# A change to a kernel

A Trainium2 kernel in raw Bass. Each change is traced through the code before it is run; then its result is given, and at the end why.

## The inputs

From the reference program:

~~~python
D_MODEL = 1024
BATCH = 1
SEQ = 512
DEPTH = 2
GRID_W = 64
Q_BLOCK = 128
ROPE_THETA = 10000.0
EPS = 1e-6
GQA_HEADS = 8
GQA_KV_HEADS = 2
GQA_GROUP = GQA_HEADS // GQA_KV_HEADS
GQA_HEAD_DIM = 64
GQA_WIDTH = GQA_HEADS * GQA_HEAD_DIM
GQA_KV_WIDTH = GQA_KV_HEADS * GQA_HEAD_DIM
MLA_HEADS = 8
MLA_Q_RANK = 256
MLA_KV_RANK = 128
MLA_NOPE_DIM = 64
MLA_ROPE_DIM = 32
MLA_V_DIM = 64
MLA_QK_DIM = MLA_NOPE_DIM + MLA_ROPE_DIM
MLA_WIDTH = MLA_HEADS * MLA_V_DIM
MIX_WIDTH = GQA_WIDTH + MLA_WIDTH
IN_SIZES = (GQA_WIDTH, GQA_KV_WIDTH, GQA_KV_WIDTH, MLA_Q_RANK, MLA_KV_RANK + MLA_ROPE_DIM)
IN_WIDTH = sum(IN_SIZES)
IN_OFFSETS = tuple(int(v) for v in np.cumsum(IN_SIZES)[:-1])
MEM_TOKENS = 256
MEM_HEADS = 4
MEM_HEAD_DIM = 128
MEM_WIDTH = MEM_HEADS * MEM_HEAD_DIM
N_EXPERTS = 16
EXPERT_FF = 512
EC_CAPACITY_FACTOR = 2
CTX_LEN = 256
N_GROUPS = 4
GROUP_W = D_MODEL // N_GROUPS
HEAD_DIM = 64
N_HEADS = GROUP_W // HEAD_DIM
NA_WIN_ROWS = 8
NA_WIN_COLS = 16
def setup_inputs(seed=0):
    out = dict(first_inputs(seed))
    for name, value in second_inputs(seed + 1).items():
        if name != "x":
            out[name + "_2"] = value
    return out
def setup_inputs(seed=0):
    import zlib
    import numpy as np
    out = dict(_drawn_inputs(seed))
    spreads = {}
    factors = {'gqa_q_norm': 3.982,
     'gqa_k_norm': 3.686,
     'mla_q_norm': 3.524,
     'out_norm_gqa': 2.927,
     'out_norm_mla': 3.155,
     'ln_mem': 8.0,
     'ln_mem_kv': 8.0,
     'ln_ffn': 3.695,
     'ln_final': 2.809,
     'norm1_g_2': 7.996,
     'norm2_g_2': 4.569,
     'na_rpb_2': 41.251,
     'sgu_ln_g_2': 8.0,
     'sgu_ln_b_2': 8.0,
     'sgu_b_2': 8.0,
     'diff_lq1_2': 8.0,
     'diff_lk1_2': 8.0,
     'diff_lq2_2': 8.0,
     'diff_lk2_2': 8.0,
     'diff_subln_g_2': 64.0,
     'final_g_2': 9.061}
    for name, (base, spread) in spreads.items():
        noise = np.random.default_rng([zlib.crc32(name.encode()), seed]).standard_normal(out[name].shape)
        drawn = base * np.exp(spread * noise) if base else spread * noise
        out[name] = __import__('jax').numpy.asarray(drawn.astype(out[name].dtype))
    for name, factor in factors.items():
        out[name] = (out[name] * factor).astype(out[name].dtype)
    return out
~~~

## The kernel

This version passes the check below. Parts that the changes do not touch are left out, as marked.

~~~python
import math
from contextlib import ExitStack
import numpy as np
import concourse.bass as bass
from concourse import mybir
from concourse.alu_op_type import AluOpType as ALU
F32 = mybir.dt.float32
F32R = mybir.dt.float32r
ACT = mybir.ActivationFunctionType
AX = mybir.AxisListType.X
ADD, MUL, SUB, MAX = ALU.add, ALU.mult, ALU.subtract, ALU.max
P = 128
D = 1024
KD = D // P
T = 512
# ... lines 16 to 18 left out
EPS = 1e-6
# ... lines 20 to 62 left out
MATS = ["ident", "one", "one1024", "one512", "one256", "one128", "head64", "rot_gqa", "rot_diff", "before"]
def constants():
# ... lines 65 to 80 left out
    mats = np.stack([m[n] for n in MATS], 1).reshape(P, -1)
# ... lines 82 to 167 left out
        self.known, self.sems, self.at = known, sems, {}
    def put(self, key, value):
        assert key not in self.at, key
        self.at[key] = value
    def after(self, key):
        sem, value = self.known[key] if self.known is not None else ("tensor_step", 1)
        return self.sems[sem], value
class Done:
    def __init__(self, steps, name):
        self.steps, self.name, self.count = steps, name, 0
# ... lines 178 to 188 left out
class Ring:
    def __init__(self, steps, name, slots):
        self.steps, self.name, self.slots, self.n, self.owner, self.former = steps, name, slots, 0, {}, None
    def take(self, key):
        slot = self.n % len(self.slots)
        self.n += 1
        self.former = self.free(self.owner[slot]) if slot in self.owner else None
        self.owner[slot] = key
        self.steps.put(("slot", self.name, key), slot)
        return self.slots[slot]
    def take_pair(self, key):
        self.n += self.n % 2
        slot = self.n % len(self.slots)
        self.n += 2
        formers = [self.free(self.owner[i]) for i in (slot, slot + 1) if i in self.owner]
        self.owner[slot] = self.owner[slot + 1] = key
        self.steps.put(("slot", self.name, key), slot)
        return self.pairs[slot // 2], formers
    def get(self, key):
        known = self.steps.known
        return self.slots[0 if known is None else known[("slot", self.name, key)]]
    def get_pair(self, key):
        known = self.steps.known
        return self.pairs[0 if known is None else known[("slot", self.name, key)] // 2]
    def free(self, key):
        return ("free", self.name, key)
def build(nc, A, known):
    ctx = ExitStack()
    with ctx:
        def sem(name):
            return ctx.enter_context(nc.semaphore(name))
        tensor_step, vector_step, scalar_step, pool_step = (sem(n) for n in ENGINES)
        sems = dict(zip(ENGINES, (tensor_step, vector_step, scalar_step, pool_step)))
        st = Steps(known, sems)
        after = st.after
# ... lines 224 to 238 left out
        def sb(name, n, dtype=F32, stack=ctx):
            return stack.enter_context(nc.sbuf_tensor(name, [P, n], dtype))
        mats = sb("mats", len(MATS) * P)
# ... lines 242 to 244 left out
        X = sb("x", KD * T)[:, :].rearrange("p (k t) -> p k t", k=KD)
# ... lines 246 to 252 left out
        def rounded(name, at, n):
            with ExitStack() as place:
                if at:
                    sb(f"below_{name}", at, stack=place)
                return sb(name, n, F32R, stack=place)
# ... lines 258 to 261 left out
        def mat(name, k=P, m=P):
            i = MATS.index(name) * P
            return mats[0:k, i:i + m]
# ... lines 265 to 268 left out
        def v1(name, l=None, k=0, rows=P):
            c = V1[name if l is None else (name, l)] + k
            return vec1[0:rows, c:c + 1]
        class Carve:
            def __init__(self, at=0):
                self.at = at
            def __call__(self, *dims):
                n = int(np.prod(dims))
                self.at += n
                assert self.at <= ARENA, (self.at, ARENA)
                return self.shaped(arena[:, self.at - n:self.at], dims)
            def shaped(self, a, dims):
                if len(dims) == 2:
                    a = a.rearrange("p (a b) -> p a b", a=dims[0])
                elif len(dims) == 3:
                    a = a.rearrange("p (a b c) -> p a b c", a=dims[0], b=dims[1])
                return a
            def rounded(self, name, *dims):
                at = self.at
                self(*dims)
                return self.shaped(rounded(name, at, self.at - at)[:, :], dims)
            def ring(self, name, n, *dims):
                return Ring(st, name, [self(*dims) for _ in range(n)])
        PB = Ring(st, "PB", banks[0:6])
        PB.pairs = [p[:, :] for p in pairs[0:3]]
        PO = Ring(st, "PO", banks[6:8])
        W = Ring(st, "W", [w[:, :] for w in weights])
# ... lines 296 to 298 left out
        def packed(key, name, lead, i, *dims):
            at, n = BLOCKS[name][i]
            src = A[name]
            for z in lead:
                src = src[z]
# ... lines 304 to 388 left out
        WF = lambda key: ("free", "W", key)
# ... lines 390 to 445 left out
        def common(c, tag, sq=3, sums=1):
# ... lines 447 to 460 left out
        def paired(c, tag, nk, p_slots, t_slots, spread=None):
# ... lines 462 to 465 left out
        B = {}
        for l in range(L):
            t = f".mix{l}"
            c = Carve()
            b = dict(TAB=c(4, T), H=c(KD, T))
            b["HL"] = Carve(4 * T).rounded(f"mix_low{l}", KD, T)
            b["HH"] = Carve(26 * T).rounded(f"mix_high{l}", KD, T)
            b["OH"] = Carve(12 * T).rounded(f"out_high_g{l}", 4, T), Carve(26 * T).rounded(f"out_high_m{l}", 4, T)
            b["H5R"], b["L5R"] = c.rounded(f"gqa_high{l}", 5, T), c.rounded(f"gqa_low{l}", 5, T)
            b.update(VG=c(TB, P), CQ=c(2, T), CKV=c(T), QM=c.ring("QM" + t, 4, T), KM=c.ring("KM" + t, 4, T), VM=c(TB, 512), KR=c(T),
# ... lines 476 to 482 stand in the diff
            b = dict(V=c(2, 512), KT=c(4, CT), H=c(KD, T), QT=c(4, T), MR=c(KD, CT), MNH=c.rounded(f"mem_high{l}", KD, CT))
            b.update(HL=Carve(4 * T).rounded(f"mem_tokens_low{l}", KD, T), MNL=Carve(16 * T).rounded(f"mem_low{l}", KD, CT))
            c = Carve(26 * T)
            b.update(HH=c.rounded(f"mem_tokens_high{l}", KD, T), O=c(4, T), OH=c.rounded(f"mem_out_high{l}", 4, T),
                     OL=Carve(34 * T).rounded(f"mem_out_low{l}", 4, T))
            b.update(common(c, t))
            b.update(paired(c, t, CT, 4, (6,)))
            B["mem", l] = b
# ... lines 491 to 497 stand in the diff
            b["XI"] = c.ring("XI" + t, 2, KD, 2 * P)
            b["OT"] = Ring(st, "OT" + t, [c.rounded(f"one_hot_turned{l}_{i}", T) for i in range(2)])
            b["YH"], b["YL"] = c.rounded(f"expert_high{l}", D), c.rounded(f"expert_low{l}", D)
            b["AFP"] = c.rounded(f"share_parts{l}", TB, EXPERTS, 2)
            b.update(TH=c.ring("TH" + t, 1, T), HH=c.ring("HH" + t, 1, T), HT=c.ring("HT" + t, 1, 4, P), AF=c(TB, EXPERTS), EX=c(TB, EXPERTS),
# ... lines 503 to 517 left out
        for l in range(L):
            c = Carve(base2)
            H = c(KD, T + CT)
# ... lines 521 to 573 left out
        VM_AT = 4
# ... lines 575 to 593 left out
        small = {key: small_sem(key) for key in [("mats",), ("vec1",), ("vec2",), ("ctx",)]
                 + [("xin", i) for i in range(4)] + [("tab1", l) for l in range(L)] + [("mem", l) for l in range(L)] + [("iota", l) for l in range(L)]
                 + [("mask", l) for l in range(L)] + [("tab2", l) for l in range(L)]}
# ... lines 597 to 632 left out
        def _(eng):
# ... lines 634 to 640 left out
            def weight_parts(key, ready="split"):
                assert key in slot_of and key not in used, key
                used.append(key)
                eng.wait_ge(*after((ready, key)))
                return [as_dims(a, dims_of[key]) for a in parts_of(key)]
# ... lines 646 to 671 left out
            def halves(parts, j, ks=range(KD)):
                return [(parts[0][:, k, P * j:P * j + P], parts[1][:, k, P * j:P * j + P]) for k in ks]
            def tile3(key, lhs, rhs, n=T, free=(), needs=()):
                o = PB.take(key)[:, 0:n]
                if PB.former:
                    eng.wait_ge(*after(PB.former))
                for k, ((ah, al), (bh, bl)) in enumerate(zip(lhs, rhs)):
                    if needs:
                        eng.wait_ge(*after(needs[k]))
                    mm(o, ah, bh, k == 0, False)
                    mm(o, ah, bl, False, False)
                    i = mm(o, al, bh, False, k == len(lhs) - 1)
                i.then_inc(*done(("out", key), *free))
            mm = lambda o, a, b, first=True, last=True: eng.matmul(o, a, b, start=first, stop=last, skip_group_check=True)
# ... lines 686 to 696 left out
            def norm_sum(tag, S, k, nk, ones, n=T, ring=PO):
                first = summed_first(tag)
                if k < first - 1:
                    return
                if first and k == first - 1:
                    eng.wait_ge(*after(("summed", tag)))
                    ring.take(("ms", tag))
                    if ring.former:
                        eng.wait_ge(*after(ring.former))
                    mm(ring.get(("ms", tag))[:, 0:n], mat(ones), S["AC"].get(tag)[:, 0:n], True, first == nk).then_inc(*done(S["AC"].free(tag), *((("out", ("ms", tag)),) if first == nk else ())))
                    return
                eng.wait_ge(*after(("sq", tag, k)))
                if k == 0:
                    ring.take(("ms", tag))
                    if ring.former:
                        eng.wait_ge(*after(ring.former))
                o = ring.get(("ms", tag))
                i = mm(o[:, 0:n], mat(ones), squares_of(tag, S).get((tag, k))[:, 0:n], k == 0, k == nk - 1)
                i.then_inc(*done(squares_of(tag, S).free((tag, k)), *((("out", ("ms", tag)),) if k == nk - 1 else ())))
            def ada(l, q, k, ring):
# ... lines 717 to 725 left out
                i.then_inc(*done(WF(("ada", l, q, k)), *((("out", ("ada", l, q)),) if k == KD - 1 else ())))
# ... lines 727 to 734 left out
            def entry_sums(tag, S):
                first = summed_first(tag)
                ring = squares_of(tag, S)
                o = PO.take(("ms", tag))
                if PO.former:
                    eng.wait_ge(*after(PO.former))
                for k in range(first, KD - 1):
                    eng.wait_ge(*after(("sq", tag, k)))
                    mm(o, mat("one1024"), ring.get((tag, k)), k == first, False).then_inc(*done(ring.free((tag, k))))
                eng.wait_ge(*after(("summed", tag)))
# ... lines 745 to 750 stand in the diff
            def turn(u, S, blocks, ready="p"):
                eng.wait_ge(*after((ready, u)))
# ... lines 753 to 813 left out
                    for u in turns[1:] if late else []:
                        turn(u, S, blocks(u), "e")
# ... lines 816 to 823 stand in the diff
                    key = ("w_in", l, t // 2)
                    w = wcur[0] = weight_parts(key) if t % 2 == 0 else wcur[0]
# ... lines 826 to 855 stand in the diff
                    eng.wait_ge(*after(("low", l, 1 + j)))
                    o = [take_bank(("S", u)) for u in heads_of(pu)]
# ... lines 858 to 864 left out
                def mla_prep(h):
# ... lines 866 to 868 left out
                    eng.wait_ge(*after(("cqn", l)))
# ... lines 870 to 874 left out
                def mla_score(pu):
                    _, _, j, q = pu
                    for u in heads_of(pu):
                        h = 2 * j + u[4]
                        eng.wait_ge(*after(("qmr", l, h)))
                        tile(("S", u), [S["QM"].get((l, h))[0:QK, q * P:q * P + P]], [S["KM"].get((l, h))[0:QK, :]],
# ... lines 881 to 891 stand in the diff
                        if c == 0:
                            eng.wait_ge(*after(("ckvn", l)))
# ... lines 894 to 906 left out
                nxt = ("mem", l)
# ... lines 908 to 919 left out
                for m in range(4):
                    if m % 2 == 0:
                        w = weight_parts(("w_mkv", l, m // 2))
                    tile3(("mk", l, m), halves(w, m % 2), MP, CT,
                          needs=[("mnl", l, k) for k in range(KD)] if m == 0 else (), free=(WF(("w_mkv", l, m // 2)),) if m % 2 else ())
# ... lines 925 to 933 left out
                HP = [(S["HH"][:, k, :], S["HL"][:, k, :]) for k in range(KD)]
# ... lines 935 to 943 left out
                    tile(("S", pu + (0,)), [S["QT"][:, j, q * P:q * P + P]], [S["KT"][:, j, :]], n=CT)
# ... lines 945 to 977 left out
                H = S["H"]
# ... lines 979 to 1071 left out
                def down(p):
                    eng.wait_ge(*after(("htc", l, p)))
                    h = S["HT"].get((l, p))
                    for ch in range(2):
# ... lines 1076 to 1082 left out
                        i.then_inc(*done(("out", ("y", l, p, ch)), *[WF(("w_down", l, p, ch, hf)) for hf in range(2)], *((S["HT"].free((l, p)),) if ch else ())))
# ... lines 1084 to 1090 left out
                nxt, NS = (("n1x", 0), B["four", 0]) if l else (("mix", 1), S)
# ... lines 1092 to 1107 left out
                    for k in range(3):
                        ada(0, 0, k, PO)
                scatter(PAIRS - 1)
# ... lines 1111 to 1117 stand in the diff
                    if n == 1 or l == 0:
                        norm_sum((f"n{n}c", l), S, k, KD, "one1024", CT)
            for l in range(L):
                S = B["four", l]
                H = S["H"]
# ... lines 1123 to 1366 left out
                for n, (kind, s, i) in enumerate(ff_chunks()):
# ... lines 1368 to 1374 left out
                    if kind == "ff1" and s == 0:
                        XP, CP = [[(S["HH"][:, k, cols], S["HL"][:, k, cols]) for k in range(KD)] for cols in (slice(0, T), slice(T, T + CT))]
                        ms = range(2 * i, 2 * i + 2)
                        if i == 0:
                            first = wh, wl
                            joint3([("f1", l, 0, m) for m in ms], [halves(first, m) for m in ms], XP, [range(KD)], T, [("hh", ("n2x", l), k) for k in range(KD)],
                                   [("h2", ("n2x", l), k) for k in range(KD)], [(), () if both else (WF(key),)],
                                   between=(lambda: norm_sums(("n2c", l), S, range(KD - 2, KD), KD, "one1024", CT)) if both else None, paired=True)
# ... lines 1383 to 1399 left out
                    else:
                        hid = S["HID"].get((l, s))
                        for m in range(4 * i, 4 * i + 4):
                            c = slice(P * (m % 4), P * (m % 4) + P)
                            for part, cols, N, tag in parts:
# ... lines 1405 to 1407 left out
                                tile3(("f2" + part, l, s, m), [(wh[:, k, c], wl[:, k, c]) for k in range(4)],
                                      [(hid[:, k, cols], hid[:, 4 + k, cols]) for k in range(4)], N,
                                      free=((WF(key),) if end else ()) + ((S["HID"].free((l, s)),) if end and i else ()),
                                      needs=[("hid", l, s, k) for k in range(4)] if m == 0 else ())
# ... lines 1412 to 1425 left out
        def _(eng):
# ... lines 1427 to 1429 left out
            eps = lambda rows=P: v1("eps", rows=rows)
# ... lines 1431 to 1433 left out
            def squares(tag, S, srcs, n=T, needs=None):
                for k, a in enumerate(srcs):
                    if needs:
                        eng.wait_ge(*after(needs(k)))
                    r, key = (S["AC"], tag) if k == 0 and summed_first(tag) else (squares_of(tag, S), (tag, k))
                    s = r.take(key)
                    if r.former:
                        eng.wait_ge(*after(r.former))
                    act(s[:, 0:n], a, ACT.Square).then_inc(*done(("sq", tag, k)))
            def root(tag, S, ring=PO, n=T, bias=None):
                eng.wait_ge(*after(("out", ("ms", tag))))
# ... lines 1445 to 1451 stand in the diff
            def copy(dst, key, src, *keys, ring=PB, **k):
                eng.wait_ge(*after(("out", key)))
                act(dst, src, **k).then_inc(*done(ring.free(key), *keys))
# ... lines 1455 to 1494 left out
            def split_high(key):
                eng.wait_ge(*after(("w", key)))
                if high_former[key]:
                    eng.wait_ge(*after(high_former[key]))
                act(parts_of(key)[0], raw_of(key)).then_inc(*done(("high", key)))
            def round_tiles(dst, src, needs, keys):
                for k, (a, b) in enumerate(zip(dst, src)):
                    eng.wait_ge(*after(needs(k)))
                    act(a, b).then_inc(*done(keys(k)))
            exp_set()
            eng.wait_ge(*after(("final_squares",)))
# ... lines 1506 to 1511 stand in the diff
            for l in range(L):
                S = B["mix", l]
# ... lines 1514 to 1528 stand in the diff
                    if t >= 1:
                        root(("g", l, t - 1), S)
                    if t in (1, 3):
# ... lines 1532 to 1538 stand in the diff
                copy(S["VG"], ("vg", l), PB.get(("vg", l)).rearrange("p (c v) -> p c v", c=TB), ("vgc", l))
                for j in range(2):
                    eng.wait_ge(*after(("out", ("cq", l, j))))
                squares(("cq", l), S, [PB.get(("cq", l, j)) for j in range(2)])
                high(4)
                def mla_prep(h):
# ... lines 1545 to 1552 left out
                    eng.wait_ge(*after(("ks", l)))
                    act(m[64:96, :], S["KR"][64:96, :]).then_inc(*done(("kmr", l, h)))
# ... lines 1555 to 1558 left out
                def out_squares(n, br):
                    squares((br, l), S, [H[:, n * 4 + j, :] for j in range(4)], needs=lambda j: (br + "c", l, j))
                def mix_between(i):
                    if i == 1:
                        root(("cq", l), S)
                        eng.wait_ge(*after(("out", ("ckv", l))))
# ... lines 1565 to 1571 stand in the diff
                        mla_prep(PREP_AT.index(i))
                    if i == NG + 4:
                        out_squares(0, "og")
                    if i == NG + 7:
                        root(("og", l), S)
# ... lines 1577 to 1592 left out
                for k in range(KD):
                    eng.wait_ge(*after(("x", ("mix", l), k)))
# ... lines 1595 to 1598 left out
                    act(s, X[:, k, :], ACT.Square).then_inc(*done(("sq", ("mem", l), k)))
# ... lines 1600 to 1607 left out
                        round_tiles([M["HH"][:, k, :] for k in range(KD)], [M["H"][:, k, :] for k in range(KD)], lambda k: ("h", ("mem", l), k), lambda k: ("hh", ("mem", l), k))
# ... lines 1609 to 1616 left out
                H = S["H"]
# ... lines 1618 to 1664 left out
                for p in range(PAIRS):
# ... lines 1666 to 1689 left out
                    for ch in range(2):
                        eng.wait_ge(*after(("out", ("y", l, p, ch))))
                        act(S["YH"][:, 512 * ch:512 * ch + 512], PB.get(("y", l, p, ch)), scale=S["GT"][:, p:p + 1]).then_inc(*done(("yh", l, p, ch)))
                    if p == PAIRS - 1 and l == 0:
                        split_high(("w_in", 1, 0))
                    if l and p == 4:
                        eng.wait_ge(*after(("vec2",)))
                        act(CE.rearrange("p a b -> p (a b)"), v2("cond", n=16), ACT.Tanh, scale=0.5).then_inc(*done(("ce",)))
                        for i in range(L):
                            eng.wait_ge(*after(("lamd", i)))
                            act(LAM[i][:, 2:4], LAM[i][:, 0:2], ACT.Exp).then_inc(*done(("lame", i)))
                exp_set()
                S4 = B["four", 0]
                if l:
                    eng.wait_ge(*after(("final_scale",)))
                    for k in range(KD):
                        eng.wait_ge(*after(("x", ("moe", l), k)))
                        r, key = (S4["AC"], ("n1x", 0)) if k == 0 else (S4["SQW"], (("n1x", 0), k))
                        s = r.take(key)
                        if r.former:
# ... lines 1710 to 1716 stand in the diff
                eng.wait_ge(*after(("xc"[r], stage, k)))
                ring, rkey = (S["AC"], key[0]) if k == 0 and summed_first(key[0]) else (S["SQ"], key)
# ... lines 1719 to 1721 left out
                act(s[:, 0:(T, CT)[r]], (X, C)[r][:, k, :], ACT.Square).then_inc(*done(("sq",) + key))
            def mod_shift(n, l, H, both, parts=None, then=None):
                for r in range(2 if both else 1):
                    tag = (f"n{n}{'xc'[r]}", l)
                    cols = slice(0, T) if r == 0 else slice(T, T + CT)
                    for k in range(KD):
                        eng.wait_ge(*after(("h", tag, k)))
                        dst = H if parts is None else parts
                        act(dst[:, k, cols], H[:, k, cols], ACT.Identity, bias=ADA[l][:, (0 if n == 1 else 24) + k, r:r + 1]).then_inc(*done(("h2" if parts is None else "hh", tag, k)))
                    if then and r == 0:
                        then()
            def block_high(l, S, r):
                H, HI, tag = S["H"], S["HI"], (("n1x", l), ("n1c", l))[r]
                cols = slice(0, T) if r == 0 else slice(T, T + CT)
                for k in range(KD):
                    eng.wait_ge(*after(("h", tag, k)))
                    act(HI[:, k, cols], H[:, k, cols], ACT.Identity, bias=ADA[l][:, k, r:r + 1]).then_inc(*done(("hh", tag, k)))
            def context_shift(l, S):
                H, tag, cols = S["H"], ("n1c", l), slice(T, T + CT)
                eng.wait_ge(scalar_step, done.count)
                for k in range(KD):
                    act(H[:, k, cols], H[:, k, cols], ACT.Identity, bias=ADA[l][:, k, 1:2]).then_inc(*done(("hs", tag, k)))
# ... lines 1744 to 1749 left out
            for l in range(L):
                both = l == 0
                S = B["four", l]
                H = S["H"]
# ... lines 1754 to 1891 left out
                def na_exps(pu):
# ... lines 1893 to 1897 left out
                    for u in heads_of(pu):
                        eng.wait_ge(*after(("nb", u)))
                        p, at = S["PR"].get(u), 2 * pu[3] + u[4]
                        src = p if pu[0] == "n" else PB.get(("S", u))[:, 0:CT]
# ... lines 1902 to 1912 left out
                def df_raw(n, j):
# ... lines 1914 to 1916 left out
                    scale = 32 ** -0.5 if n == "dq" else 1.0
# ... lines 1918 to 2007 left out
                def between():
# ... lines 2009 to 2015 left out
                for n, (kind, s, i) in enumerate(order):
# ... lines 2017 to 2027 left out
                    for m in range(2 * i, 2 * i + 2):
# ... lines 2029 to 2031 left out
                        N = T + CT if both else T
# ... lines 2033 to 2048 left out
        def _(eng):
            done = Done(st, "vector_step")
            meet = done.meet
            stt = lambda o, a, s, b, p, q: eng.scalar_tensor_tensor(out=o, in0=a, scalar=s, in1=b, op0=p, op1=q)
            tt = eng.tensor_tensor
            ts = eng.tensor_scalar
            eng.wait_ge(*after(("vec1",)))
            for l in range(L):
                ts(v1("gqa_q", l), v1("gqa_q", l), 64 ** -0.5, None, MUL).then_inc(*done())
# ... lines 2058 to 2061 left out
            ts(final[:, KD:2 * KD], final[:, KD:2 * KD], EPS, None, ADD).then_inc(*done(("final_squares",)))
# ... lines 2063 to 2068 left out
            tt(s[0], s[0], s[1], ADD).then_inc(*done())
            eng.wait_ge(vector_step, done.count)
            ts(s[0], s[0], 0.5, None, MUL).then_inc(*done(("final_scale",)))
            eng.wait_ge(vector_step, done.count)
            def newton(y, m, n, *keys, src_free=(), eps=EPS):
                stt(n, y, -0.5, y, MUL, MUL).then_inc(*done())
                eng.wait_ge(vector_step, done.count)
                stt(n, m, eps, n, ADD, MUL).then_inc(*done(*src_free))
                eng.wait_ge(vector_step, done.count)
                stt(y, n, 1.5, y, ADD, MUL).then_inc(*done(*keys))
                eng.wait_ge(vector_step, done.count)
            def rstd(tag, S, ring=PO, n=T, eps=EPS):
                eng.wait_ge(*after(("y", tag)))
# ... lines 2082 to 2089 stand in the diff
            def tops(pu, S, n):
                for u in heads_of(pu):
                    s = S["ST"].take(u)
# ... lines 2093 to 2095 left out
                    eng.tensor_reduce(s[:, 0:1], PB.get(("S", u))[:, 0:n], AX, MAX, negate=True).then_inc(*done(("nb", u)))
# ... lines 2097 to 2111 left out
            def out_scaled(okey, S, w, dst, key):
                eng.wait_ge(*after(("out", okey)))
                eng.wait_ge(*after(("rbc", okey)))
                if okey[0] == "on":
                    tt(from_rows(dst), by_column(PO.get(okey)), by_column(S["RB"].get(okey)), MUL).then_inc(*done(PO.free(okey), S["RB"].free(okey), key))
# ... lines 2117 to 2135 left out
            def split_low(key):
                eng.wait_ge(*after(("high", key)))
                high, low = parts_of(key)
                tt(low, raw_of(key), high, SUB).then_inc(*done(("split", key)))
            def low_tiles(dst, src, high, needs, keys):
                for k, (a, b, h) in enumerate(zip(dst, src, high)):
                    eng.wait_ge(*after(needs(k)))
                    tt(a, b, h, SUB).then_inc(*done(keys(k)))
            def add_x(stage, m, key):
                eng.wait_ge(*after(("out", key)))
                tt(X[:, m, :], X[:, m, :], PB.get(key), ADD).then_inc(*done(PB.free(key), ("x", stage, m)))
# ... lines 2147 to 2153 stand in the diff
                            eng.wait_ge(*after(("sq", tag, 0)))
                        eng.wait_ge(*after(("sq", tag, k)))
                        tt(a, a, squares_of(tag, S).get((tag, k)), ADD).then_inc(*done(squares_of(tag, S).free((tag, k)), *((("summed", tag),) if k == summed_first(tag) - 1 else ())))
# ... lines 2157 to 2168 stand in the diff
                    q = S["QN"].take(("g", l, t))
# ... lines 2170 to 2176 stand in the diff
                    eng.wait_ge(*after(("out", key)))
                    tt(S["TBB"], PO.get(key), S["TAB"][:, 1, :], MUL).then_inc(*done(PO.free(key)))
                    eng.wait_ge(vector_step, done.count)
                    eng.wait_ge(*after(("ta", ("g", l, t))))
                    tt(a, a, S["TBB"], ADD).then_inc(*done(("rope", l, t), S["QN"].free(("g", l, t))))
                    eng.wait_ge(vector_step, done.count)
                def low(t):
# ... lines 2184 to 2189 stand in the diff
                    if t:
                        gqa_rope(t - 1)
# ... lines 2192 to 2194 left out
                split_low(("w_o", l, 0))
                low(3)
                low(4)
                R, E, K = slice(64, 96), slice(96, 128), S["KR"]
                def mla_rope(h):
# ... lines 2200 to 2205 left out
                    tt(q[R, :], q[R, :], S["TBB"][R, :], ADD).then_inc(*done(("qmr", l, h)))
                    eng.wait_ge(vector_step, done.count)
                def out_low(n):
                    low_tiles([S["HL"][:, 4 * n + j, :] for j in range(4)], [H[:, 4 * n + j, :] for j in range(4)], [S["OH"][n][:, j, :] for j in range(4)],
                              lambda j: ("onh", l, 4 * n + j), lambda j: ("onl", l, 4 * n + j))
                def out_norm(n, br):
                    t = [H[:, 4 * n + j, :] for j in range(4)]
                    apply((br, l), S, t, t, lambda k: v1("out_g" if n == 0 else "out_m", l, k), lambda k: (("on", l, 4 * n + k),))
# ... lines 2214 to 2225 stand in the diff
                        tt(K[R, :], K[R, :], S["TBB"][R, :], ADD).then_inc(*done(("ks", l)))
                        eng.wait_ge(vector_step, done.count)
# ... lines 2228 to 2256 left out
                low_tiles([M["HL"][:, k, :] for k in range(KD)], [M["H"][:, k, :] for k in range(KD)], [M["HH"][:, k, :] for k in range(KD)],
                          lambda k: ("hh", tag, k), lambda k: ("hl", tag, k))
# ... lines 2259 to 2264 left out
                H = S["H"]
# ... lines 2266 to 2276 left out
                H = S["H"]
# ... lines 2278 to 2300 left out
                E = slice(0, EXPERTS)
# ... lines 2302 to 2405 left out
            def mod_norm(n, l, S, H, both, parts=None, then=None):
                for r in range(2 if both else 1):
                    tag = (f"n{n}{'xc'[r]}", l)
                    N = (T, CT)[r]
                    cols = slice(0, T) if r == 0 else slice(T, T + CT)
                    R = B["df", l] if tag[0] == "n2x" else S
# ... lines 2412 to 2423 left out
            def ada_columns(l, q, ring):
                key = ("adT", l, q)
                eng.wait_ge(*after(("out", key)))
                src = ring.get(key).rearrange("p (c g r) -> p g c r", c=4, g=4)
# ... lines 2428 to 2435 left out
            for l in range(L):
# ... lines 2437 to 2566 left out
                for j in range(2):
                    for i in range(1 + both):
# ... lines 2569 to 2572 left out
                        bias = v2("sgu_b", l, 128 * j, n=128).unsqueeze(1).broadcast_to([P, n, P])
# ... lines 2574 to 2605 left out
                            eng.tensor_reduce(s[:, 0:1], PB.get(("S", u))[:, 0:CT], AX, MAX, negate=True).then_inc(*done(("nb", u)))
                            continue
                        eng.wait_ge(*after(("bl", u)))
                        eng.tensor_tensor_reduce(p, PB.get(("S", u)), S["BM"].get(u), -1.0, 3.0e38, ADD, ALU.min,
                                                 s[:, 0:1]).then_inc(*done(PB.free(("S", u)), S["BM"].free(u), ("nb", u)))
# ... lines 2611 to 2725 left out
                for n, (kind, s, i) in enumerate(order):
# ... lines 2727 to 2731 left out
                    if kind == "ff1":
                        for m in range(2 * i, 2 * i + 2):
                            N = T + CT if both else T
# ... lines 2735 to 2900 left out
        for name, src in (("ln_mix", "ln_mix"), ("mla_q", "mla_q_norm"), ("mla_kv", "mla_kv_norm"), ("out_g", "out_norm_gqa"),
                          ("out_m", "out_norm_mla"), ("ln_mem", "ln_mem"), ("ln_mkv", "ln_mem_kv"), ("ln_ffn", "ln_ffn")):
# ... lines 2903 to 2922 left out
def kernel(**inputs):
# ... lines 2924 to 2942 left out
    def program(known):
        nc = bacc.Bacc("TRN2", target_bir_lowering=False, num_devices=1)
        A = {n[3:]: nc.dram_tensor(n, a.shape, F32, kind="ExternalInput").ap() for n, a in arrays.items()}
        A["out"] = nc.dram_tensor("out_x", (D, T), F32, kind="ExternalOutput").ap()
# ... lines 2947 to 2952 left out
~~~

## The check

Each version is built for the chip and then run in the instruction-level simulator with its race detector on. The run must end, and the outputs must be finite and agree with the reference within bounds. A version can fail by a data race, a semaphore race, a deadlock, NaN or inf, wrong values, a read of memory that it has not written, or a refusal by the build. The simulator fills memory that was never written with NaN and refuses most reads of bytes that still belong to an earlier tile.

## Change 1, to the kernel above

~~~diff
--- before.py
+++ after.py
@@ -476,7 +476,10 @@
                      QN=c.ring("QN" + t, 2, T), TA=c.ring("TA" + t, 2, T), TBB=c(T))
             b.update(common(c, t))
             b.update(paired(c, t, T, 4, (2, 2)))
-            b["SQW"] = Ring(st, "SQW" + t, [b["H"][:, k, :] for k in range(KD)])
+            b["SQW"] = Ring(st, "SQW" + t, [Carve((16 + k) * T)(T) for k in range(KD)])
+            b["YM"], b["EPS"] = b["VM"][:, 3, :], b["VM"][:, 0, :]
+            b["EE"] = Carve(35 * T).rounded(f"eps_parts{l}", T)
+            b["EO"] = Carve(36 * T).rounded(f"eps_ones{l}", P)
             B["mix", l] = b
             t = f".mem{l}"
             c = Carve()
@@ -491,7 +494,7 @@
             t = f".moe{l}"
             c = Carve(KEPT if l else 0)
             b = dict(H=(Carve(0) if l else c)(KD, T), HNH=c.rounded(f"rows_high{l}", TB, D))
-            b["SQW"] = Ring(st, "SQW" + t, [Carve(c.at - (KD - k) * T)(T) for k in range(KD)])
+            b["SQW"] = Ring(st, "SQW" + t, [Carve(c.at - (KD - k) * T if l else (16 + k) * T)(T) for k in range(KD)])
             low_at = c.at
             b["HNL"], b["HN"] = c.rounded(f"rows_low{l}", TB, D), Carve(low_at)(TB, D)
             b["OH"] = c.rounded(f"one_hot{l}", TB, EXPERTS * CAP)
@@ -745,6 +748,19 @@
                 mm(o, mat("one1024"), S["AC"].get(tag), False, False).then_inc(*done(S["AC"].free(tag)))
                 eng.wait_ge(*after(("sq", tag, KD - 1)))
                 mm(o, mat("one1024"), ring.get((tag, KD - 1)), False, True).then_inc(*done(ring.free((tag, KD - 1)), ("out", ("ms", tag))))
+            def token_eps(l, o):
+                S = B["mix", l]
+                eng.wait_ge(*after(("ee", l)))
+                return mm(o, S["EO"][0:64, :], S["EE"][0:64, :], False, True)
+            def head_sums(tag, S, nk, ones):
+                l = tag[1]
+                o = PO.take(("ms", tag))
+                if PO.former:
+                    eng.wait_ge(*after(PO.former))
+                for k in range(nk):
+                    eng.wait_ge(*after(("sq", tag, k)))
+                    mm(o, mat(ones), S["SQ"].get((tag, k)), k == 0, False).then_inc(*done(S["SQ"].free((tag, k))))
+                token_eps(l, o).then_inc(*done(("out", ("ms", tag))))
             def norm_sums(tag, S, ks, nk, ones, n=T, ring=PO):
                 for k in ks:
                     norm_sum(tag, S, k, nk, ones, n, ring)
@@ -816,8 +832,6 @@
             for l in range(L):
                 S = B["mix", l]
                 H, tag = S["H"], ("mix", l)
-                if l == 0:
-                    entry_sums(tag, S)
                 meet(tag)
                 HP = [(S["HH"][:, k, :], S["HL"][:, k, :]) for k in range(KD)]
                 def gqa_raw(t):
@@ -826,30 +840,33 @@
                     tile3(("raw", l, t), halves(w, t % 2), HP, free=(WF(key),) if t % 2 else ())
                 wcur = [None]
                 def gqa_sum(t):
-                    norm_sum(("g", l, t), S, 0, 1, "head64")
+                    head_sums(("g", l, t), S, 1, "head64")
                 def gqa_turn(t):
                     eng.wait_ge(*after(("qn", l, t)))
                     tile(("rot", l, t), [mat("rot_gqa")], [S["QN"].get(("g", l, t))], ring=PO)
                 w = weight_parts(("w_in", l, 0), "high")
                 joint3([("raw", l, 0), ("raw", l, 1)], [halves(w, 0), halves(w, 1)], HP, [range(KD)], T,
-                       [("hh", tag, k) for k in range(KD)], [("hl", tag, k) for k in range(KD)], [(), (WF(("w_in", l, 0)),)], ("w_in", l, 0))
-                gqa_sum(0)
+                       [("hh", tag, k) for k in range(KD)], [("hl", tag, k) for k in range(KD)], [(), (WF(("w_in", l, 0)),)], ("w_in", l, 0),
+                       between=lambda: entry_sums(tag, B["moe", 0] if l else S))
                 for t in range(2, 5):
                     gqa_raw(t)
-                    gqa_sum(t - 1)
-                    gqa_turn(t - 2)
+                    gqa_sum(t - 2)
+                    if t > 2:
+                        gqa_turn(t - 3)
                 tile3(("vt", l), halves(wcur[0], 1), HP, free=(WF(("w_in", l, 2)),))
+                gqa_sum(3)
+                gqa_turn(2)
+                w = weight_parts(("w_in", l, 3))
+                tile3(("cq", l, 0), halves(w, 0), HP)
                 gqa_sum(4)
                 gqa_turn(3)
-                w = weight_parts(("w_in", l, 3))
-                tile3(("cq", l, 0), halves(w, 0), HP)
-                gqa_turn(4)
                 eng.wait_ge(*after(("vtc", l)))
                 o = take_bank(("vg", l))
                 for c in range(TB):
                     i = tr(o[:, c * P:c * P + P], S["KR"][:, c * P:c * P + P])
                 i.then_inc(*done(("out", ("vg", l))))
                 tile3(("cq", l, 1), halves(w, 1), HP, free=(WF(("w_in", l, 3)),))
+                gqa_turn(4)
                 def gqa_score(pu):
                     _, _, j, q = pu
                     eng.wait_ge(*after(("low", l, 0)))
@@ -881,11 +898,11 @@
                              free=(S["QM"].free((l, h)), S["KM"].free((l, h))) if q == TB - 1 else ())
                 def mix_between(i):
                     if i == 1:
-                        norm_sums(("cq", l), S, range(2), 2, "one256")
+                        head_sums(("cq", l), S, 2, "one256")
                         w = wcur[0] = weight_parts(("w_in", l, 4))
                         tile3(("ckv", l), halves(w, 0), HP)
                     if i == 2:
-                        norm_sums(("ckv", l), S, range(1), 1, "one128")
+                        head_sums(("ckv", l), S, 1, "one128")
                         tile3(("kr", l), halves(wcur[0], 1), HP, free=(WF(("w_in", l, 4)),))
                     if VM_AT <= i < VM_AT + TB:
                         c = i - VM_AT
@@ -1111,7 +1128,8 @@
                 if l:
                     for k in range(3, 6):
                         ada(0, 0, k, PO)
-                entry_sums(nxt, NS)
+                if l:
+                    entry_sums(nxt, NS)
             def norm_pairs(n, l, S, ks):
                 for k in ks:
                     norm_sum((f"n{n}x", l), S, k, KD, "one1024")
@@ -1445,7 +1463,10 @@
                 y = S["Y"].take(tag)[:, 0:n]
                 if S["Y"].former:
                     eng.wait_ge(*after(S["Y"].former))
-                act(y, ring.get(("ms", tag))[:, 0:n], ACT.Ln, bias=eps() if bias is None else bias).then_inc(*done())
+                if tag[0] in ("g", "cq", "ckv"):
+                    act(y, ring.get(("ms", tag))[:, 0:n], ACT.Ln).then_inc(*done())
+                else:
+                    act(y, ring.get(("ms", tag))[:, 0:n], ACT.Ln, bias=eps() if bias is None else bias).then_inc(*done())
                 eng.wait_ge(scalar_step, done.count)
                 act(y, y, ACT.Exp, scale=-0.5).then_inc(*done(("y", tag)))
                 eng.wait_ge(scalar_step, done.count)
@@ -1506,6 +1527,13 @@
             act(final[:, 0:KD], final[:, KD:2 * KD], ACT.Ln).then_inc(*done())
             eng.wait_ge(scalar_step, done.count)
             act(final[:, 0:KD], final[:, 0:KD], ACT.Exp, scale=0.5).then_inc(*done(("final_root",)))
+            def tokens_high(l, ks, needs):
+                for k in ks:
+                    eng.wait_ge(*after(needs(k)))
+                    act(B["mix", l]["HH"][:, k, :], X[:, k, :], ACT.Copy, scale=v1("ln_mix", l, k)).then_inc(*done(("hh", ("mix", l), k)))
+            tokens_high(0, range(4), lambda k: ("xin", k // 2))
+            split_high(("w_in", 0, 0))
+            tokens_high(0, range(4, KD), lambda k: ("xin", k // 2))
             squares(("mix", 0), B["mix", 0], [X[:, k, :] for k in range(KD)], needs=lambda k: ("xin", k // 2))
             eng.wait_ge(*after(("mats",)))
             act(ident_rounded[:, :], mat("ident")).then_inc(*done(("ident_rounded",)))
@@ -1514,15 +1542,19 @@
                 H, tag = S["H"], ("mix", l)
                 for other in meet(tag):
                     eng.wait_ge(*other)
-                root(tag, S)
-                if l == 0:
-                    split_high(("w_in", 0, 0))
                 def high(t):
                     eng.wait_ge(*after(("rope", l, t)))
                     act(S["H5R"][:, t, :], S["TA"].get(("g", l, t))).then_inc(*done(("high5", l, t)))
-                round_tiles([S["HH"][:, k, :] for k in range(KD)], [H[:, k, :] for k in range(KD)], lambda k: ("h", tag, k), lambda k: ("hh", tag, k))
+                eng.wait_ge(*after(("mats",)))
+                act(S["EO"][0:64, :], mat("one1024", 64), scale=32.0).then_inc(*done())
                 split_high(("w_in", l, 1))
                 split_high(("w_in", l, 2))
+                eng.wait_ge(*after(("out", ("ms", tag))))
+                act(S["YM"], PO.get(("ms", tag)), ACT.Ln, bias=eps()).then_inc(*done())
+                eng.wait_ge(scalar_step, done.count)
+                act(S["YM"], S["YM"], ACT.Exp, scale=-0.5).then_inc(*done(("y", tag)))
+                eng.wait_ge(*after(("eps", l)))
+                act(S["EE"][0:64, :], S["EPS"][0:64, :]).then_inc(*done(("eh", l)))
                 for t in range(5):
                     eng.wait_ge(*after(("out", ("raw", l, t))))
                     squares(("g", l, t), S, [PB.get(("raw", l, t))])
@@ -1532,7 +1564,6 @@
                         split_high(("w_in", l, 3 + t // 2))
                     if t >= 2:
                         high(t - 2)
-                copy(S["KR"], ("vt", l), PB.get(("vt", l)), ("vtc", l))
                 root(("g", l, 4), S)
                 split_high(("w_o", l, 0))
                 high(3)
@@ -1565,7 +1596,8 @@
                         squares(("ckv", l), S, [PB.get(("ckv", l))])
                     if i == 2:
                         root(("ckv", l), S)
-                        copy(S["KR"][64:128, :], ("kr", l), PB.get(("kr", l))[64:128, :], ("krc", l))
+                    if i == VM_AT:
+                        eng.wait_ge(*after(("krc", l)))
                     if VM_AT <= i < VM_AT + TB:
                         copy(S["VM"][:, i - VM_AT, :], ("vm", l, i - VM_AT), PB.get(("vm", l, i - VM_AT)))
                     if i in PREP_AT:
@@ -1710,7 +1742,8 @@
                             eng.wait_ge(*after(r.former))
                         act(s, X[:, k, :], ACT.Square, scale=final[:, k:k + 1]).then_inc(*done(("sq", ("n1x", 0), k)))
                 else:
-                    squares(("mix", 1), S, [X[:, k, :] for k in range(KD)], needs=lambda k: ("x", ("moe", l), k))
+                    tokens_high(1, range(KD), lambda k: ("x", ("moe", 0), k))
+                    squares(("mix", 1), S, [X[:, k, :] for k in range(KD)])
             def mod_square(n, l, S, k, r):
                 key = ((f"n{n}{'xc'[r]}", l), k)
                 stage = ("ff", 0) if n == 1 else ("o2", l)
@@ -2082,8 +2115,8 @@
                 y = S["Y"].get(tag)[:, 0:n]
                 newton(y, ring.get(("ms", tag))[:, 0:n], S["N"][:, 0:n], src_free=(ring.free(("ms", tag)),), eps=eps)
                 return y
-            def apply(tag, S, src, dst, gains, names, n=T, ring=PO, frees=()):
-                y = rstd(tag, S, ring, n)
+            def apply(tag, S, src, dst, gains, names, n=T, ring=PO, frees=(), eps=EPS):
+                y = rstd(tag, S, ring, n, eps)
                 for k in range(len(src)):
                     keys = names(k) + ((S["Y"].free(tag),) if k == len(src) - 1 else ()) + (tuple(frees[k]) if frees else ())
                     stt(dst[k], src[k], gains(k), y, MUL, MUL).then_inc(*done(*keys))
@@ -2147,7 +2180,16 @@
             for l in range(L):
                 S = B["mix", l]
                 H, tag = S["H"], ("mix", l)
-                if l == 0:
+                def tokens_low(ks):
+                    for k in ks:
+                        eng.wait_ge(*after(("hh", tag, k)))
+                        stt(S["HL"][:, k, :], X[:, k, :], v1("ln_mix", l, k), S["HH"][:, k, :], MUL, SUB).then_inc(*done(("hl", tag, k)))
+                if l:
+                    tokens_low(range(KD))
+                else:
+                    tokens_low(range(4))
+                    split_low(("w_in", 0, 0))
+                    tokens_low(range(4, KD))
                     a = S["AC"].get(tag)
                     for k in range(1, summed_first(tag)):
                         if k == 1:
@@ -2157,12 +2199,14 @@
                         eng.wait_ge(vector_step, done.count)
                 for other in meet(tag):
                     eng.wait_ge(*other)
-                apply(tag, S, [X[:, k, :] for k in range(KD)], [H[:, k, :] for k in range(KD)], lambda k: v1("ln_mix", l, k), lambda k: (("h", tag, k),))
-                if l == 0:
-                    split_low(("w_in", 0, 0))
-                low_tiles([S["HL"][:, k, :] for k in range(KD)], [H[:, k, :] for k in range(KD)], [S["HH"][:, k, :] for k in range(KD)],
-                          lambda k: ("hh", tag, k), lambda k: ("hl", tag, k))
                 split_low(("w_in", l, 1))
+                eng.wait_ge(*after(("out", ("ms", tag))))
+                m = PO.get(("ms", tag))
+                ts(S["EPS"], m, EPS, EPS, ADD, MUL).then_inc(*done(("eps", l)))
+                eng.wait_ge(*after(("eh", l)))
+                tt(S["EE"][32:64, :], S["EPS"][32:64, :], S["EE"][32:64, :], SUB).then_inc(*done(("ee", l)))
+                eng.wait_ge(*after(("y", tag)))
+                newton(S["YM"], m, S["N"], src_free=(PO.free(("ms", tag)),))
                 split_low(("w_in", l, 2))
                 eng.wait_ge(*after(("tab1", l)))
                 def gqa_norm(t):
@@ -2170,7 +2214,7 @@
                     if S["QN"].former:
                         eng.wait_ge(*after(S["QN"].former))
                     apply(("g", l, t), S, [PB.get(("raw", l, t))], [q], lambda k: v1("gqa_q" if t else "gqa_k", l), lambda k: (("qn", l, t),),
-                          frees=[(PB.free(("raw", l, t)),)])
+                          frees=[(PB.free(("raw", l, t)),)], eps=0.0)
                 def gqa_rope(t):
                     key = ("rot", l, t)
                     a = S["TA"].get(("g", l, t))
@@ -2184,6 +2228,9 @@
                     eng.wait_ge(*after(("high5", l, t)))
                     tt(S["L5R"][:, t, :], S["TA"].get(("g", l, t)), S["H5R"][:, t, :], SUB).then_inc(*done(("low", l, t), S["TA"].free(("g", l, t))))
                 for t in range(5):
+                    if t == 4:
+                        eng.wait_ge(*after(("out", ("vt", l))))
+                        tt(S["KR"], PB.get(("vt", l)), S["YM"], MUL).then_inc(*done(PB.free(("vt", l)), ("vtc", l)))
                     gqa_norm(t)
                     if t in (2, 4):
                         split_low(("w_in", l, 2 + t // 2))
@@ -2214,12 +2261,15 @@
                 def mix_between(i):
                     if i == 1:
                         apply(("cq", l), S, [PB.get(("cq", l, j)) for j in range(2)], [S["CQ"][:, j, :] for j in range(2)], lambda k: v1("mla_q", l, k),
-                              lambda k: (("cqn", l),) if k else (), frees=[(PB.free(("cq", l, j)),) for j in range(2)])
+                              lambda k: (("cqn", l),) if k else (), frees=[(PB.free(("cq", l, j)),) for j in range(2)], eps=0.0)
                     if i == 2:
                         apply(("ckv", l), S, [PB.get(("ckv", l))], [S["CKV"]], lambda k: v1("mla_kv", l), lambda k: (("ckvn", l),),
-                              frees=[(PB.free(("ckv", l)),)])
+                              frees=[(PB.free(("ckv", l)),)], eps=0.0)
+                    if i == 3:
+                        eng.wait_ge(*after(("out", ("kr", l))))
+                        tt(K[64:128, :], PB.get(("kr", l))[64:128, :], S["YM"][64:128, :], MUL).then_inc(*done(PB.free(("kr", l)), ("krc", l)))
+                        eng.wait_ge(vector_step, done.count)
                     if i == 4:
-                        eng.wait_ge(*after(("krc", l)))
                         tt(S["TBB"][R, :], K[E, :], S["TAB"][E, 3, :], MUL).then_inc(*done())
                         tt(K[R, :], K[R, :], S["TAB"][R, 2, :], MUL).then_inc(*done())
                         eng.wait_ge(vector_step, done.count)
~~~

### Trace

1. Hunks in order.
- Allocation: mix `SQW` moves from `H` to arena 16T..24T. New names are `YM`=`VM[:,3]`, `EPS`=`VM[:,0]`, and F32R `EE` (35T) and `EO` (36T, P columns). Moe layer-0 `SQW` also moves to 16T..24T.
- PE: new `token_eps` and `head_sums` on PO. `entry_sums` moves into `joint3`'s `between`. The `gqa_sum`/`gqa_turn` calls come one tile later. The end-of-moe `entry_sums` runs only if l.
- ACT: `root` drops eps for g/cq/ckv. `tokens_high` writes `HH` from X. `EO`, `YM`, `EE` are written. The `vt` and `kr` copies are removed and a `krc` wait is added.
- DVE: `tokens_low`, `EPS`, the `EE` low rows, `newton(YM)`, and `vt`/`kr` scaled by `YM` into `KR`.

2. Mathematics. The projections now act on x·g without rstd y. A head norm needs ms_raw + eps/y², and 1/y² = m+EPS. `ts(EPS, m, EPS, EPS, ADD, MUL)` gives (m+EPS)·EPS. `EO` = (1/1024)·32 = 1/32. Rows 0:32 of `EE` hold the high part and rows 32:64 the low part, so the 64-row matmul adds 32·hi/32 + 32·lo/32 = EPS term. V and kr have no later norm and are multiplied by `YM`. Tokens lie on the free axis there, because `vt` is transposed afterwards. The formula agrees with the old one.

3. Layout. TAB is 0-4T, H 4-12T, H5R 12-17T, L5R 17-22T, VG 22-23T, CQ 23-25T, CKV 25-26T, QM 26-30T, KM 30-34T, VM 34-38T, KR 38-39T. So EPS is 34-35T, EE 35-36T (VM[1]), EO 36T..36.25T (VM[2]) and YM 37-38T (VM[3]). HL covers 4-12T and HH 26-34T, disjoint from all four. HL aliases H, which explains moving `SQW` off H.

4. `SQW` at 16-24T against H5R[4], L5R, VG, CQ[0]. `entry_sums` reads the squares on PE before `("out",("ms",tag))`. ACT waits that key before `high` and the `VG` copy. DVE waits it before `low` and the `CQ` write. These overlaps are ordered.

5. Writes of EPS, EE, EO, YM. DVE writes `EPS` after `out ms`. ACT waits `("eps",l)`, writes `EE[0:64]`, signals `eh`. DVE waits `eh`, rewrites `EE[32:64]`, signals `ee`, and PE waits `ee`. `EO` has no key of its own, but its `done()` is earlier on `scalar_step` than `eh`, and the ScalarE queue is strict FIFO, so the count for `eh` includes it. Both SBUF inputs of the subtract start at partition 32, so no cross-quadrant pair arises.

6. VM reuse. ACT copies into `VM[:, i-4]` for i=4..7. The copy waits `out vm`, which PE issues after `head_sums(ckv)`; matmuls complete in program order, so the last `EE`/`EO` reads are done. The DVE reads of `EPS` and `YM` precede `krc`, and ACT waits `krc` at `i == VM_AT`. Closed by that added wait. In layer 1, `EO` and `EE` are written after `meet(tag)`.

7. The PO bank holding `("ms",tag)`. PE writes it and signals `("out",("ms",tag))`. Two engines then wait on that same key.
- ACT: `eng.wait_ge(*after(("out", ("ms", tag))))` then `act(S["YM"], PO.get(("ms", tag)), ACT.Ln, bias=eps())`, a read of all 128 partitions × 512 columns.
- DVE: `eng.wait_ge(*after(("out", ("ms", tag))))` then `ts(S["EPS"], m, EPS, EPS, ADD, MUL)` with `m = PO.get(("ms", tag))`, the same bank and quadrants.

Does anything order the two reads? In the old code DVE touched the bank only in `rstd`, after `("y",tag)`, which follows the Ln.

ACT's waits before the Ln are `meet`, `mats`, `("w",key)` and `high_former` in `split_high` for w_in 1 and 2, and `out ms`. `high_former` concerns an earlier user of the weight parts. `("eps",l)` is waited only after Ln and Exp.

From `meet` on, DVE's waits before `ts` are `meet`, `("high",("w_in",l,1))` and `out ms`. That high key is signalled two ACT instructions before the Ln. `eh` and `y` are waited only after `ts`.

No edge runs in either direction, and both reads are released by one PE increment. The Trainium skill, "PSUM — Partial Sum Buffer", states that any two of the three engines on one bank × quadrant at once raise `PSUM_COLLISION`, ScalarE read against VectorE read included, and that colliding readers get wrong data. This is an unordered bank conflict, at l=0 and again at l=1. The later `newton` reads of `m` follow `("y",tag)` and are safe.

8. Other ACT/DVE bank pairs. `vt` and `kr` are now read by DVE alone after their `out` keys. `raw` t is read by ACT in `squares`, and DVE reads it after `("y",("g",l,t))`, later than that square. `cq` and `ckv` follow the same chain through `y`.

9. Same-engine hazards. Ln→Exp on `YM` has `wait_ge(scalar_step, done.count)`. `newton` ends with a vector wait before the `YM` readers. The `kr` multiply is followed by a vector wait before the i==4 reads of K. `tokens_high` reads `v1("ln_mix")` after `final_squares`, which DVE signals after its `vec1` wait.

10. Deadlock check with PO (2 slots). Takes run ms(s0), g0(s1), g1(s0), rot0(s1), g2(s0), rot1, g3, rot2, g4, rot3, rot4.
- g1 waits for the free of ms, which `newton` gives after `y`.
- rot0 waits for the free of g0, given in `gqa_norm(0)`. g2 waits for the free of g1, given in `gqa_norm(1)`; both need only earlier PE work.
- g3 waits for g2, g4 for g3, each rot for the rot two takes earlier in its slot. rot4 lands on s0 after g4 and is freed by `gqa_norm(4)`.
- DVE at t=4 waits `out vt`, issued on PE after `gqa_turn(1)`. `gqa_norm(3)` comes before that on DVE and needs `gqa_sum(3)`, issued just after `vt`, needing g2 free.
- PB (6 slots): raw0-4 and vt, then cq0 reuses raw0's slot, freed early; the starting slot depends on `joint3`, which is left out.
- `entry_sums` in `between` needs squares that ACT issues before `meet`. The bodies of `meet` and `joint3` are left out.

No cycle shows in the printed lines.

11. Layer-1 early writes. `tokens_high(1)` and `tokens_low` write HH (26-34T) and HL (4-12T) before `meet`, over moe buffers. Each write k follows `("x",("moe",0),k)`. Whether moe buffers in those ranges are still read for later k depends on scatter lines left out; HL[k] over moe H (0-8T) is long consumed. This stays a possible later race, undecided here.

12. Operands. `EE` and `EO` are both F32R with K=64 from partition 0, accumulating onto an fp32 group with `start=False` on set bits. The `ts` and the `tt` multiplies each take one PSUM input. Both are legal by the printed lines.

13. Weighing. The values and waits otherwise close. The first fault met is step 7: ACT's Ln and DVE's `ts` read the `("ms",("mix",0))` bank with no order between them, on every schedule, early in layer 0. The step 11 overlap is only possible and comes later. The forecast is a PSUM bank conflict reported as a data race.

Verdict before the run: it fails with a data race (chance of passing: 22 in 100).

### Result

The version failed with a data race.

~~~text
PsumBankConflict: PSUM bank conflict (core 0): Activation READ(banks_3) and the earlier DVE READ(banks_3) both use PSUM bank 6, partitions 0-31, and nothing orders them: the earlier instruction is DVE instruction #24 and engine Activation is only synchronized with DVE instructions through #22.
Prior Instruction I-22529 : DVE TensorScalarPtr wait:S[tensor_step]>=3 out=[dt.float32@arena_set+17408:[[31168, 128], [1, 512]]] in=[dt.float32@banks_3_set:[[1024, 128], [1, 512]], 0.000001, 0.000001] op0=AluOpType.add reverse0=False op1=AluOpType.mult reverse1=False apply_transpose=False is_tensor_scalar_addr=False is_scalar_tensor_tensor=False is_tensor_tensor_scan=False negate_second_output=False  update:S[vector_step]++1
Current Instruction I-18300 : ACT Activation wait:S[tensor_step]>=3 out=[dt.float32@arena_set+18944:[[31168, 128], [1, 512]]] in=[dt.float32@banks_3_set:[[1024, 128], [1, 512]], dt.float32@vec1_set+98:[[100, 128], [1, 1]], 1, 0] func=ActivationFunctionType.Ln  update:S[scalar_step]++1
~~~

## Trying a fix

Step 7 found this fault. DVE #24 is its `ts` into `EPS` (offset 17408 = 34T), and I-18300 is its Ln into `YM` (18944 = 37T). Both carry `tensor_step>=3` on bank 6. A repair must order them; waiting for `("eps", l)` before the Ln does so in both layers.

~~~diff
--- before.py
+++ after.py
@@ -1551,8 +1551,8 @@
                 split_high(("w_in", l, 2))
                 eng.wait_ge(*after(("out", ("ms", tag))))
+                eng.wait_ge(*after(("eps", l)))
                 act(S["YM"], PO.get(("ms", tag)), ACT.Ln, bias=eps()).then_inc(*done())
                 eng.wait_ge(scalar_step, done.count)
                 act(S["YM"], S["YM"], ACT.Exp, scale=-0.5).then_inc(*done(("y", tag)))
-                eng.wait_ge(*after(("eps", l)))
                 act(S["EE"][0:64, :], S["EPS"][0:64, :]).then_inc(*done(("eh", l)))
                 for t in range(5):
~~~

The DVE read now completes before the Ln starts, and `newton` still follows `("y", tag)`, so every pair on the bank is ordered. No cycle arises: `ts` needs only `meet`, the w_in 1 high part and the sums, all earlier. `EE` is still written after `("eps", l)`. The risk is a second fault hidden so far, chiefly the early layer-1 writes over moe buffers or an order in left-out lines; a pass is the likelier outcome. Chance of passing: 70 in 100.

The patched version passed the check.

The run confirms the order within the simulator; the patched version was not run on a chip. The patch cures the fault and keeps the change whole, giving up only the overlap of the two reads that the rule forbids. "`ts` needs only `meet`, the w_in 1 high part and the sums" is false: DVE's earlier `tokens_low` waits for `hh` keys, and at l=0 `split_low(("w_in", 0, 0))` waits too. No cycle follows.

## Why change 1 failed

The deciding rule comes from the Trainium skill, "PSUM — Partial Sum Buffer": two engines may not access one bank × quadrant at once, reads against reads included. In the original kernel DVE read the sum only in `rstd`, after `("y",tag)`, which follows the Ln. By the same page a chip is harmed where the reads overlap: `PSUM_COLLISION`, status 1004, and mostly wrong data for the readers (not run).

The trace in hindsight. Step 7 decided it.

Step 10 says "rot4 lands on s0 after g4 and is freed by `gqa_norm(4)`". With two slots, g4 is the ninth take (s0), rot3 the tenth (s1), rot4 the eleventh (s0); `gqa_norm(4)` frees g4, the former owner, while `gqa_rope(4)` frees rot4. No cycle follows.

Steps 10 and 11 rested on left-out lines (`meet`, `joint3`, scatter). The patched version keeps the early layer-1 writes of step 11 and the PO order, and it passed, so the simulator found neither race nor deadlock there; the chip is not run.

To carry over. When a change lets two engines access one PSUM bank in the same quadrant, reads included, look for a chain of waits that makes one access finish before the other starts. Waiting on the same producer's key does not by itself order two readers.
